# A change to a kernel

A Trainium2 kernel in raw Bass. Each change is traced through the code before it is run; then its result is given, and at the end why.

## The inputs

From the reference program:

~~~python
D_MODEL = 1024
BATCH = 1
SEQ = 256
DEPTH = 2
N_HEADS = 16
QK_NOPE_DIM = 64
QK_ROPE_DIM = 32
QK_DIM = QK_NOPE_DIM + QK_ROPE_DIM
V_HEAD_DIM = 64
Q_LORA_RANK = 384
KV_LORA_RANK = 256
ROPE_THETA = 10000.0
Q_BLOCK = 128
HYENA_WIDTH = 1024
HYENA_ORDER = 2
SHORT_CONV_WIDTH = 3
FILTER_EMB_DIM = 33
FILTER_HIDDEN = 64
DECAY_TARGET = 1e-2
FAST_DECAY_PCT = 0.3
SLOW_DECAY_PCT = 1.5
N_EXPERTS = 16
EC_CAPACITY_FACTOR = 2
EXPERT_FF = 1408
N_BRANCHES = 2
RMS_EPS = 1e-6
COL_Q = 0
COL_KV = COL_Q + Q_LORA_RANK
COL_KROPE = COL_KV + KV_LORA_RANK
COL_HYENA = COL_KROPE + QK_ROPE_DIM
COL_GATE = COL_HYENA + (HYENA_ORDER + 1) * HYENA_WIDTH
IN_COLS = COL_GATE + N_BRANCHES * D_MODEL
kernel_name = "hybrid_mla_hyena_ec_moe_encoder"
~~~

The reference program's inputs, by name, type and shape:

~~~text
x: float32 [1, 256, 1024]
norm1_w: float32 [2, 1024]
w_in: float32 [2, 1024, 5792]
q_a_norm_w: float32 [2, 384]
w_q_b: float32 [2, 384, 1536]
kv_a_norm_w: float32 [2, 256]
w_kv_b: float32 [2, 256, 2048]
q_norm_w: float32 [2, 96]
k_norm_w: float32 [2, 96]
short_conv_w: float32 [2, 3, 3072]
short_conv_b: float32 [2, 3072]
filt_w1: float32 [2, 33, 64]
filt_b1: float32 [2, 64]
filt_freq1: float32 [2, 64]
filt_w2: float32 [2, 64, 64]
filt_b2: float32 [2, 64]
filt_freq2: float32 [2, 64]
filt_w3: float32 [2, 64, 2048]
filt_skip: float32 [2, 2, 1024]
w_attn_branch: float32 [2, 1024, 1024]
w_hyena_branch: float32 [2, 1024, 1024]
w_out: float32 [2, 1024, 1024]
norm2_w: float32 [2, 1024]
router_w: float32 [2, 1024, 16]
expert_w_gate: float32 [2, 16, 1024, 1408]
expert_w_up: float32 [2, 16, 1024, 1408]
expert_w_down: float32 [2, 16, 1408, 1024]
~~~

## The kernel

This version passes the check below. Parts that the changes do not touch are left out, as marked.

~~~python
from contextlib import ExitStack
import concourse.bass as bass
from concourse import mybir
F32 = mybir.dt.float32
ALU = mybir.AluOpType
ACT = mybir.ActivationFunctionType
AX = mybir.AxisListType
ds = bass.ds
P = 128
D, S, DEPTH = 1024, 256, 2
SB, DB = S // P, D // P
NH, NOPE, ROPE, VD = 16, 64, 32, 64
# ... lines 13 to 17 left out
E, FF = 16, 1408
CAP = 2 * S // E
GROUP = P // CAP
NG = E // GROUP
CT = P // CAP
FT = FF // CT
KF = [P, P, FT - 2 * P]
NF = 384
HW = 512
EPS = 1e-6
FREE = 1
# ... lines 29 to 38 left out
C_ID, C_F, C_IF = 0, 128, 128 + SB * NF
# ... lines 40 to 42 left out
C_ONES = C_IOTA + P
C_FEAT = C_ONES + 1
C_EPS = C_FEAT + S
C_N = C_EPS + 1
# ... lines 47 to 50 left out
PI_BELOW = 3.1415925
V_N1, V_QA, V_KVA = 0, DB, DB + QB
# ... lines 53 to 60 stand in the diff
          filt12, filt3, w_gate, w_up, w_down, out):
    with ExitStack() as ctx:
        def sb(name, cols):
            return ctx.enter_context(nc.sbuf_tensor(name, [P, cols], F32))
        def sem(name):
            return ctx.enter_context(nc.semaphore(name))
        ring = sb("ring", 2 * SLOT)
        R = sb("region", 12 * 1024)
        xt = sb("x", SB * D)
        xnT_t = sb("xnT", DB * S)
        uT_t = sb("uT", 24 * S)
        aT_t = sb("attnT", DB * S)
        W = sb("work", 3072)
        cst = sb("consts", C_N)
        vec = sb("vec", V_N)
        fvec = sb("fvec", W_N)
        qkw = sb("qkw", 2 * QK)
        small = sb("small", 340)
        ps_t = ctx.enter_context(nc.psum_tensor("ps", [P, 8, 512], F32))
        def bank(b, n=512, off=0, rows=P, row0=0):
            return ps_t[row0:row0 + rows, b, off:off + n]
# ... lines 82 to 85 left out
        uT = uT_t[:, :].rearrange("p (c s) -> p c s", s=S)
        aT = aT_t[:, :].rearrange("p (i s) -> p i s", s=S)
        xn = R[:, 0:SB * D].rearrange("p (b d) -> p b d", b=SB)
        q_t = R[:, 0:SB * NH * QK].rearrange("p (b c) -> p b c", b=SB)
        q4 = R[:, 0:SB * NH * QK].rearrange("p (b h c) -> p b h c", b=SB, h=NH)
# ... lines 91 to 102 stand in the diff
        lat = W[:, 0:SB * LAT].rearrange("p (b c) -> p b c", b=SB)
        latT = W[:, SB * LAT:SB * LAT + 5 * S].rearrange("p (i s) -> p i s", s=S)
# ... lines 105 to 112 stand in the diff
        gm_t = W[:, 1024:2048].rearrange("p (t c) -> p t c", t=2)
        qsq = uT_t[:, 3072:6144].rearrange("p (b h c) -> p b h c", b=SB, h=NH)
# ... lines 115 to 119 left out
        o_sb = uT_t[:, 1024:2048]
        pick = uT_t[:, 2048:2304].rearrange("p (b c) -> p b c", b=SB)
# ... lines 122 to 137 stand in the diff
        ssqk = small[:, 12:76]
        rqk = small[:, 76:140]
# ... lines 140 to 146 left out
        kt = small[:, 286:288]
        hsum, hinv, hskip = small[:, 288:304], small[:, 304:320], small[:, 320:336]
# ... lines 149 to 155 stand in the diff
            a = UNIT0 + unit_slot(n) * UNIT
            return ring[:, a:a + UNIT]
        def unit8(n):
            return unit(n).rearrange("p (i c) -> p i c", i=DB)
        wkv = unit(0).rearrange("p (i c) -> p i c", i=KVB)
# ... lines 161 to 172 stand in the diff
        aff_dve affT_psum pos_dve pos_psum
# ... lines 174 to 184 stand in the diff
                    if n == 0:
                        sp.wait_ge(s["kv_psum"], (L + 1) * 8)
                    elif n < 7:
                        sp.wait_ge(s["proj_psum"], L * 24 + 4 * n)
                    elif n < 15:
                        sp.wait_ge(s["branch_psum"], L * 8 + (4 if n < 11 else 8))
                    else:
                        sp.wait_ge(s["wout_psum"], L * 4 + 2 * (n - 14))
                sp.wait_ge(s["post_dve"], L * 4 + FREE)
                sp.dma_start(vec[:, :], vecs[L]).then_inc(s["vec_in"], 16)
                sp.dma_start(qkw[:, :], qkw_in[ds(L, 1), :].to_broadcast([P, 2 * QK])).then_inc(s["qkw_in"], 16)
                sp.wait_ge(s["gate_done"], L * E + FREE)
                sp.dma_start(ring[:, 0:M2AT], w_lat[L]).then_inc(s["wlat_in"], 16)
# ... lines 198 to 206 stand in the diff
                    if n == 3:
                        sp.wait_ge(s["q_psum"], (L + 1) * 6)
                    if n >= RING:
                        unit_is_used(n - RING)
                    sp.dma_start(unit(n), units_in[L, n]).then_inc(unit_in[unit_slot(n)], 16)
                def load_gate(e):
                    sp.dma_start(wg, w_gate[L * E + e].rearrange("(i p) f -> p i f", p=P)).then_inc(s["wg_in"], 16)
                def load_up(e):
                    sp.dma_start(wu, w_up[L * E + e].rearrange("(i p) f -> p i f", p=P)).then_inc(s["wu_in"], 16)
                def load_down(e):
                    w = w_down[L * E + e].rearrange("(j f) d -> f j d", j=CT)
                    sp.dma_start(wd[:, :, 0, :], w[0:P]).then_inc(s["wd_in"], 16)
# ... lines 219 to 229 stand in the diff
                    sp.wait_ge(s["up_done"], L * E + e + FREE)
                    load_up(e)
                    sp.wait_ge(s["o_psum"], L * E + e + FREE)
                    load_down(e)
# ... lines 234 to 239 stand in the diff
                pool.wait_ge(s["qkw_scaled"], L + 1)
# ... lines 241 to 245 left out
        @block.tensor
# ... lines 247 to 252 stand in the diff
                pe.wait_ge(s["consts_in"], 16)
                pe.wait_ge(s["xn_ready"], L + 1)
                for b in range(4):
                    for c in range(4):
# ... lines 257 to 266 stand in the diff
                for t in range(SB):
# ... lines 268 to 275 left out
                def next_block():
# ... lines 277 to 281 left out
                    if b >= 2:
                        pe.wait_ge(s["conv_dve"], L * 24 + b - 1)
# ... lines 284 to 287 left out
                def half_block(b, k):
                    n, j = 1 + b // 4, b % 4
                    for i in range(4 * k, 4 * k + 4):
                        m = mm(bank(b % 2, S), unit8(n)[:, i, j * P:(j + 1) * P], xnT[:, i],
                               start=i == 0, stop=i == DB - 1)
# ... lines 293 to 301 stand in the diff
                    for t in range(SB):
# ... lines 303 to 305 left out
                pe.wait_ge(s["wqb_in"], 16 * (L + 1))
                pe.wait_ge(s["latT_dve"], 2 * (L + 1))
                pe.wait_ge(s["latT_act"], L + 1)
                for g in range(6):
                    t, c = g // 3, g % 3
                    if g >= 4:
                        pe.wait_ge(s["conv_dve"], L * 24 + g - 3)
# ... lines 313 to 331 left out
                for h in range(NH + 1):
# ... lines 333 to 358 left out
                    if h >= 1:
                        pe.wait_ge(s["pT_dve"], L * NH + g + 1)
                        if g % 2 == 0 and g >= 2:
                            pe.wait_ge(s["oT_act"], L * (NH // 2) + g // 2)
                        for kb in range(SB):
# ... lines 364 to 400 stand in the diff
                        pe.wait_ge(s["post_dve"], L * 4 + it - 1 + FREE)
# ... lines 402 to 431 left out
                for i in range(DB):
                    c, j = i // 4, i % 4
                    for g in range(4):
# ... lines 435 to 442 left out
                        src = (xnT, xnT, aT, uT)[g]
# ... lines 444 to 465 left out
                pe.wait_ge(s["fvec_in"], 16 * (L + 1))
                pe.wait_ge(s["xn2T_dve"], 2 * (L + 1))
                pe.wait_ge(s["xn2T_act"], 2 * (L + 1))
                for i in range(DB):
# ... lines 470 to 480 stand in the diff
                m.then_inc(s["affT_psum"], 1)
                pe.wait_ge(s["consts_in"], 16)
                pe.wait_ge(s["pos_dve"], L + 1)
# ... lines 484 to 490 stand in the diff
                    for i in range(DB):
# ... lines 492 to 495 left out
                    pe.wait_ge(s["xs_dve"], L * NG + g + 1 + FREE)
                    for q in range(GROUP):
                        n = L * E + g * GROUP + q
                        for w, b, arrived, read, done in ((wg, 2, "wg_in", "sil_act", "gate_done"),
                                                          (wu, 3, "wu_in", "hid_dve", "up_done")):
                            pe.wait_ge(s[arrived], 16 * n + 16)
                            pe.wait_ge(s[read], n + FREE)
# ... lines 503 to 515 left out
                        pe.wait_ge(s["wd_in"], 48 * n + 48)
                        pe.wait_ge(s["hT_dve"], n + 1)
                        pe.wait_ge(s["o_act"], n + FREE)
                        pe.wait_ge(s["o_dve"], n + FREE)
                        for c in range(2):
                            for b in range(3):
                                for j in range(CT):
                                    m = mm(bank(c, rows=CAP, row0=CAP * j),
# ... lines 524 to 529 stand in the diff
                            if k == 0:
                                pe.wait_ge(s["o_act"], n + 1 + FREE)
                            if k == 1:
                                pe.wait_ge(s["o_dve"], n + 1 + FREE)
# ... lines 534 to 539 stand in the diff
            def conv(L, b):
                ch = uT_block(b)
# ... lines 542 to 547 stand in the diff
            for n in ("sil_act", "o_act"):
                act.sem_inc(s[n], FREE)
            with act.Fori(0, DEPTH) as L:
                act.wait_ge(s["x_dve"], L * E * 4 + FREE)
                for t in range(SB):
                    af(W[:, t * D:(t + 1) * D], x3[:, t], ACT.Square, accum_out=n1[:, t:t + 1])
                act.drain()
                af(n1[:, 2:4], n1[:, 0:2], ACT.Sqrt, bias=eps, scale=1.0 / D).then_inc(s["norm1_rms"], 1)
                act.wait_ge(s["vec_in"], 16 * (L + 1))
                for b in (1, 3):
                    act.wait_ge(s["xnT_psum"], L * 4 + b + 1)
# ... lines 559 to 566 stand in the diff
                    af(uT_t[:, t * KSC + QR:t * KSC + QR + KVR], bank(4 + 2 * t, KVR), ACT.Square,
                       accum_out=lr[:, 2 + t:3 + t])
                act.drain()
                af(lr[:, 4:6], lr[:, 0:2], ACT.Sqrt, bias=eps, scale=1.0 / QR)
                af(lr[:, 6:8], lr[:, 2:4], ACT.Sqrt, bias=eps, scale=1.0 / KVR).then_inc(s["lat_rms"], 1)
                conv(L, 0)
                act.wait_ge(s["latT_psum"], L * 3 + 2)
# ... lines 574 to 581 stand in the diff
                    act.wait_ge(s["q_psum"], L * 6 + g + 1)
                    af(qsq_flat[:, g * 512:(g + 1) * 512], bank((3 + g) % 7), ACT.Square)
                    af(q_t[:, t, c * 512:(c + 1) * 512], bank((3 + g) % 7), ACT.Copy).then_inc(s["q_act"], 1)
                for t in range(SB):
                    act.wait_ge(s["kv_dve"], L * 8 + 4 * t + 2)
                    af(ksq[:, t], k4[:, t, :, 0:NOPE], ACT.Square).then_inc(s["ksq_act"], 1)
# ... lines 588 to 590 left out
                af(rqk[:, :], ssqk[:, :], ACT.Sqrt, bias=eps, scale=1.0 / QK).then_inc(s["qkrms_act"], 1)
# ... lines 592 to 594 left out
                for h in range(NH + 1):
                    if h < NH:
                        act.wait_ge(s["qkT_psum"], L * NH + h + 1)
                        af(qkT[0:QK, h % 2], bank(2, rows=QK), ACT.Copy).then_inc(s["qkT_act"], 1)
# ... lines 599 to 605 left out
                    if h >= 1 and h % 2 == 0:
# ... lines 607 to 627 stand in the diff
                        m = af(z_t[:, it % 2, t], bank(t), ACT.Copy)
# ... lines 629 to 631 left out
                for it in range(4):
# ... lines 633 to 636 left out
                    af(prod2[64:128, 2], prod2[0:64, 1], ACT.Copy).then_inc(s["shift_act"], 1)
                for i in range(DB):
# ... lines 639 to 641 left out
                    af(sg[:, i % 2], bank(2 * (i % 2)), ACT.Sigmoid).then_inc(s["sig_act"], 1)
# ... lines 643 to 645 left out
                act.drain()
                af(n2[:, 2:4], n2[:, 0:2], ACT.Sqrt, bias=eps, scale=1.0 / D).then_inc(s["norm2_rms"], 1)
                act.wait_ge(s["fvec_in"], 16 * (L + 1))
                for b in (1, 3):
                    act.wait_ge(s["xn2T_psum"], L * 4 + b + 1)
# ... lines 651 to 663 stand in the diff
                    act.wait_ge(s["gselT_psum"], n + 1)
# ... lines 665 to 670 stand in the diff
            recip, copy, reduce = nc.vector.reciprocal, nc.vector.tensor_copy, nc.vector.tensor_reduce
            def conv(L, b):
# ... lines 673 to 675 left out
                stt(uT[:, ch, 1:S], bank(pb, S - 1), vec[:, V_CW + ch:V_CW + ch + 1], uT[:, ch, 1:S],
                    ALU.mult, ALU.add)
# ... lines 678 to 688 stand in the diff
                ts(turns, turns, ROUND, None, ALU.subtract)
                dve.drain()
                src = a
                for part in TWO_PI_PARTS:
                    stt(rest, turns, -part, src, ALU.mult, ALU.add)
                    dve.drain()
                    src = rest
                ts(rest, rest, PI_BELOW, -PI_BELOW, ALU.min, ALU.max).then_inc(s["arg_dve"], 1)
            def rope(T, A, B, cos, sin, swap=None):
                tt(A, T, cos, ALU.mult)
                tt(B[:, :, 0], T[:, :, 1], sin, ALU.mult)
                tt(B[:, :, 1], T[:, :, 0], sin, ALU.mult)
# ... lines 701 to 706 stand in the diff
                dve.wait_ge(s["norm1_rms"], L + 1)
                recip(n1[:, 0:2], n1[:, 2:4])
                dve.drain()
# ... lines 710 to 712 left out
                dve.wait_ge(s["vec_in"], 16 * (L + 1))
                for b in (0, 2):
                    dve.wait_ge(s["xnT_psum"], L * 4 + b + 1)
# ... lines 716 to 722 stand in the diff
                recip(lr[:, 0:4], lr[:, 4:8])
                dve.drain()
# ... lines 725 to 733 left out
                dve.wait_ge(s["latT_psum"], L * 3 + 3)
# ... lines 735 to 741 stand in the diff
                krA2 = small[:, 204:268].rearrange("p (b c) -> p b c", b=SB)
                tt(krA2, kraw, kraw, ALU.mult)
                tt(kr2, kraw, qkw[:, QK + NOPE:2 * QK].unsqueeze(1).to_broadcast([P, SB, ROPE]), ALU.mult)
                dve.drain()
                reduce(kss, krA2, AX.X, ALU.add)
                dve.drain()
# ... lines 748 to 750 left out
                for g in range(8):
                    t, c = g // 4, g % 4
                    dve.wait_ge(s["kv_psum"], L * 8 + g + 1)
                    src = bank((3 + g % 6) % 7)
# ... lines 755 to 793 left out
                for h in range(NH + 1):
                    g = h - 1
                    if h >= 1:
# ... lines 797 to 799 left out
                        dve.drain()
# ... lines 801 to 808 left out
                    if h >= 1:
                        dve.wait_ge(s["pT_psum"], L * NH + g + 1)
# ... lines 811 to 849 stand in the diff
                    tt(prod[:, 1], bank(3), sp_[1], ALU.mult)
                    tt(prod[:, 3], bank(3), sp_[0], ALU.mult)
                    tt(prod2[:, 0], bank(4), sp_[2], ALU.mult)
                    tt(prod2[:, 1], bank(4), sp_[3], ALU.mult).then_inc(s["prod_dve"], 1)
                def spectrum(it):
                    dve.drain()
# ... lines 856 to 900 left out
                dve.drain()
# ... lines 902 to 904 left out
                dve.wait_ge(s["fvec_in"], 16 * (L + 1))
                for b in (0, 2):
                    dve.wait_ge(s["xn2T_psum"], L * 4 + b + 1)
                    for i in (2 * b, 2 * b + 1):
                        m = ts(aT[:, i], bank(b, S, (i % 2) * S), fvec[:, W_N2 + i:W_N2 + i + 1], None, ALU.mult)
# ... lines 910 to 915 stand in the diff
                dve.wait_ge(s["lexp_act"], L + 1)
                recip(lmax[:, 2:4], lmax[:, 2:4])
                dve.drain()
# ... lines 919 to 924 stand in the diff
                for _ in range(CAP // 8):
                    nc.vector.max(top8, work)
                    dve.drain()
                    nc.vector.match_replace(work, top8, work, -1.0)
                    dve.drain()
                ts(picked, work, 0.0, None, ALU.is_lt)
                dve.drain()
                nc.vector.tensor_tensor_scan(rank, picked, picked, 0.0, ALU.add, ALU.max)
                dve.drain()
                tt(ptok, rank, picked, ALU.mult)
                dve.drain()
                ts(ptok, ptok, 1.0, None, ALU.subtract).then_inc(s["pos_dve"], 1)
# ... lines 937 to 943 stand in the diff
                               pos[:, t, ds(g * GROUP, GROUP)].unsqueeze(2).to_broadcast([P, GROUP, CAP]),
                               ALU.is_equal)
                    m.then_inc(s["pick_dve"], 1)
                    dve.wait_ge(s["xs_psum"], L * NG + g + 1)
# ... lines 948 to 952 left out
                    for q in range(GROUP):
# ... lines 954 to 959 left out
                        dve.wait_ge(s["sil_act"], n + 1 + FREE)
                        dve.wait_ge(s["up_done"], n + 1 + FREE)
                        tt(hid_e, sil, bank(3, FT), ALU.mult).then_inc(s["hid_dve"], 1)
                        dve.wait_ge(s["hT_psum"], n + 1)
                        copy(hT[:, 0:2 * P], bank(5, 2 * P))
                        copy(hT[0:KF[2], 2 * P:3 * P], bank(5, P, 2 * P, rows=KF[2])).then_inc(s["hT_dve"], 1)
                        dve.wait_ge(s["o_psum"], n + 1 + FREE)
                        copy(o_sb[:, 512:1024], bank(1)).then_inc(s["o_dve"], 1)
                        for k in range(4):
                            t, c = k // 2, k % 2
# ... lines 970 to 975 stand in the diff
    th = np.pi * (2 * k + 1) / NF
# ... lines 977 to 992 left out
    pos = np.arange(S, dtype=f32)
# ... lines 994 to 1002 left out
    decay = np.exp(-tau[:, None] * delta[None]).astype(f32)
    decay = np.ascontiguousarray(decay.reshape(SB, P, D).transpose(1, 0, 2))
    return c, decay
def kernel(**inputs):
# ... lines 1007 to 1010 left out
    def cols(v):
# ... lines 1012 to 1023 stand in the diff
    kv0, rope0, hy0 = QR, QR + KVR, QR + KVR + ROPE
# ... lines 1025 to 1028 left out
    def half(w, c0):
        return w[..., c0:c0 + HW].reshape(DEPTH, P, UNIT)
    w_a, w_h, w_o = k_major(a["w_attn_branch"]), k_major(a["w_hyena_branch"]), k_major(a["w_out"])
    for c in range(2):
        units += [half(w_in, hy0 + p * D + c * HW) for p in range(3)]
# ... lines 1034 to 1047 stand in the diff
    nc = bacc.Bacc("TRN2", target_bir_lowering=False, num_devices=1)
    arrays, args = {}, []
# ... lines 1050 to 1057 left out
~~~

## The check

Each version is built for the chip and then run in the instruction-level simulator with its race detector on. The run must end, and the outputs must be finite and agree with the reference within bounds. A version can fail by a data race, a semaphore race, a deadlock, NaN or inf, wrong values, a read of memory that it has not written, or a refusal by the build. The simulator fills memory that was never written with NaN and refuses most reads of bytes that still belong to an earlier tile. The race detector takes semaphore waits and drains, with what follows from them, as order. Queue order serves between TensorE's matmuls and transposes, except in the row-tile case below; on another engine it does not order a compute instruction's write after an earlier compute instruction's read, whatever the distance. It also counts as data races, when nothing orders them, two engines on one PSUM bank and 32-partition quadrant, reads included; two matmuls from different row tiles of one tiling mode into one bank and quadrant; and two Pool instructions in which different Q7 cores both read or both write the same 16 partitions, the cores being counted from each operand's start partition. A wait on an engine's compute instruction covers its earlier compute instructions. Most reads of SBUF or PSUM bytes last written under another tensor's name are refused, padding included.

## Change 1, to the kernel above

~~~diff
--- before.py
+++ after.py
@@ -53,8 +53,7 @@
 V_CW = V_KVA + KVB
 V_CB = V_CW + 3 * 24
 V_SKIP = V_CB + 24
-V_FB1 = V_SKIP + 16
-V_N = V_FB1 + 4
+V_N = V_SKIP + 16
 W_N2, W_RT = 0, DB
 W_N = DB + DB * E
 def build(nc, x_in, vecs, fvecs, qkw_in, consts_in, decay_in, w_lat, w_q_b, units_in,
@@ -91,12 +90,6 @@
         k0 = SB * NH * QK
         k4 = R[:, k0:2 * k0].rearrange("p (b h c) -> p b h c", b=SB, h=NH)
         v_t = R[:, 2 * k0:2 * k0 + SB * D].rearrange("p (b c) -> p b c", b=SB)
-        w3 = R[0:64, 8192:8192 + 2048]
-        w12 = R[0:64, 10240:10432]
-        h2T = R[0:64, 10432:10432 + S]
-        h1T = R[0:64, 10688:10688 + S]
-        rr = R[0:64, 10944:10944 + 768]
-        habs = R[:, 10688:11712]
         spec = R[:, 0:8192].rearrange("p (n b c) -> p n b c", n=2, b=4)
         z_t = R[:, 8192:10240].rearrange("p (h b c) -> p h b c", h=2, b=SB)
         prod = R[:, 10240:12288].rearrange("p (k c) -> p k c", k=4)
@@ -105,8 +98,17 @@
         p_t = W[:, 0:1024].rearrange("p (t b k) -> p t b k", t=2, b=SB)
         pT_t = W[:, 1024:2048].rearrange("p (t b k) -> p t b k", t=2, b=SB)
         qkT = W[:, 2048:3072].rearrange("p (t c) -> p t c", t=2)
+        w3 = aT_t[0:64, :]
         decay = W[:, 0:2048].rearrange("p (b c) -> p b c", b=SB)
+        w12 = W[0:64, 2048:2244]
+        w12v = W[0:64, 2240:2244]
+        rr = W[0:64, 2244:3012]
+        h1T = uT_t[0:64, 0:S]
+        h2T = uT_t[0:64, 5264:5264 + S]
         hflt = W[:, 2048:3072].rearrange("p (b c) -> p b c", b=SB)
+        habs = uT_t[:, 3904:4928]
+        spec_out = uT_t[:, 5520:5520 + HW]
+        spec_first = R[:, 8192:8192 + 3 * HW].rearrange("p (f c) -> p f c", f=3)
         yT_t = W[:, 0:1536].rearrange("p (b c) -> p b c", b=3)
         prod2 = W[:, 1536:3072].rearrange("p (b c) -> p b c", b=3)
         sg = W[:, 0:1024].rearrange("p (t c) -> p t c", t=2)
@@ -122,16 +124,17 @@
         gsel = uT_t[:, 2304:2560].rearrange("p (b c) -> p b c", b=SB)
         gselT = uT_t[:, 2560:2816]
         sil = uT_t[:, 2816:2816 + FT]
-        hid_e = uT_t[:, 3200:3200 + FT]
-        hT = uT_t[:, 3584:3584 + 3 * P]
-        lgT = uT_t[0:E, 4096:4096 + S]
-        work = uT_t[0:E, 4352:4352 + S]
-        rank = uT_t[0:E, 4608:4608 + S]
-        picked = uT_t[0:E, 4864:4864 + S]
-        ptok = uT_t[0:E, 5120:5120 + S]
-        top8 = uT_t[0:E, 5376:5384]
-        aff = uT_t[:, 5400:5400 + SB * E].rearrange("p (b e) -> p b e", b=SB)
-        pos = uT_t[:, 5440:5440 + SB * E].rearrange("p (b e) -> p b e", b=SB)
+        hid_e = uT_t[:, 3168:3168 + FT]
+        hT = uT_t[:, 3520:3520 + 3 * P]
+        lgT = uT_t[0:E, 3904:3904 + S]
+        work = uT_t[0:E, 4160:4160 + S]
+        rank = uT_t[0:E, 4416:4416 + S]
+        picked = uT_t[0:E, 4672:4672 + S]
+        ptok = uT_t[0:E, 4928:4928 + S]
+        top8 = uT_t[0:E, 5184:5192]
+        aff = uT_t[:, 5200:5200 + SB * E].rearrange("p (b e) -> p b e", b=SB)
+        pos_flat = uT_t[:, 5232:5232 + SB * E]
+        pos = pos_flat.rearrange("p (b e) -> p b e", b=SB)
         ones = cst[:, C_ONES:C_ONES + 1]
         n1 = small[:, 0:4]
         lr = small[:, 4:12]
@@ -149,7 +152,6 @@
         krB = uT_t[:, 2600:2664].rearrange("p (b t c) -> p b t c", b=SB, t=2)
         qsq_rows = uT_t[:, 3072:6144].rearrange("p (r c) -> p r c", c=QK)
         ksq_rows = aT_t[:, :].rearrange("p (r c) -> p r c", c=NOPE)
-        pos_flat = uT_t[:, 5440:5440 + SB * E]
         m1 = ring[:, 0:M2AT].rearrange("p (i c) -> p i c", i=DB)
         m2 = ring[:, M2AT:M2AT + QB * NH * QK].rearrange("p (i c) -> p i c", i=QB)
         def unit(n):
@@ -161,12 +163,13 @@
         wg = ring[:, 0:SLOT].rearrange("p (i f) -> p i f", i=DB)
         wu = ring[:, SLOT:2 * SLOT].rearrange("p (i f) -> p i f", i=DB)
         wd = R[:, :].rearrange("p (j b d) -> p j b d", j=CT, b=3)
-        names = """x_in consts_in vec_in fvec_in qkw_in filt_in decay_in wlat_in wqb_in wg_in wu_in wd_in out_done
+        spec_dram = nc.dram_tensor("spectra", (4, 3, P, HW), F32, kind="Internal").ap()
+        names = """x_in consts_in vec_in fvec_in qkw_in w12_in filt_in wlat_in wqb_in wg_in wu_in wd_in out_done
         norm1_rms xn_ready xnT_psum xnT_dve xnT_act lat_psum lat_rms lat_ready latT_psum latT_dve latT_act
         filt_psum arg_dve sin_act q_psum q_act kv_psum kv_dve ksq_act qkss_dve qkrms_act qw_pool qkw_scaled qk_ready
         proj_psum conv_act conv_dve
         qkT_psum qkT_act score_psum max_dve exp_act p_dve pT_psum pT_dve pv_psum oT_act
-        f3_psum h_dve habs_act dft_psum hsum_psum spec_dve swap_act
+        f3_psum h_dve habs_act dft_psum hsum_psum hsum_dve spec_dve
         zT_psum z_act zf_psum prod_dve shift_act yf_dve y_psum post_dve
         gate_psum branch_psum sig_act merged_dve
         wout_psum xmid_dve norm2_rms xn2_dve xn2T_psum xn2T_dve xn2T_act lgT_psum lgT_dve lg_psum lmax_dve lexp_act
@@ -174,11 +177,16 @@
         pick_dve xs_psum xs_dve gsel_dve gselT_psum gselT_act gate_done up_done sil_act hid_dve hT_psum hT_dve
         o_psum o_act o_dve y2_psum x_dve""".split()
         s = {n: sem(n) for n in names}
+        spec_stored = [sem(f"spec_stored{f}") for f in range(3)]
+        spec_in = [sem(f"spec_in{i}") for i in range(4)]
         unit_in = [sem(f"unit_in{i}") for i in range(RING)]
         block = ctx.enter_context(nc.Block())
         @block.sync
         def _(sp):
             sp.dma_start(cst[:, :], consts_in).then_inc(s["consts_in"], 16)
+            sp.dma_start(w12, filt12[0]).then_inc(s["w12_in"], 16)
+            sp.dma_start(w3, filt3[0]).then_inc(s["filt_in"], 16)
+            sp.dma_start(decay, decay_in).then_inc(s["filt_in"], 16)
             sp.dma_start(x3, x_in.rearrange("a (b p) d -> p (a b) d", p=P)).then_inc(s["x_in"], 16)
             with sp.Fori(0, DEPTH) as L:
                 def unit_is_used(n):
@@ -198,9 +206,6 @@
                 sp.dma_start(m2, w_q_b[L].rearrange("(i p) c -> p i c", p=P)).then_inc(s["wqb_in"], 16)
                 sp.wait_ge(s["up_done"], L * E + FREE)
                 sp.dma_start(unit(0), units_in[L, 0]).then_inc(unit_in[unit_slot(0)], 16)
-                sp.wait_ge(s["o_psum"], L * E + FREE)
-                sp.dma_start(w12, filt12[L]).then_inc(s["filt_in"], 16)
-                sp.dma_start(w3, filt3[L]).then_inc(s["filt_in"], 16)
                 sp.wait_ge(s["xs_dve"], L * NG + FREE)
                 sp.dma_start(fvec[:, :], fvecs[L]).then_inc(s["fvec_in"], 16)
                 for n in range(1, NU):
@@ -219,11 +224,15 @@
                     sp.dma_start(wd[:, :, 1, :], w[P:2 * P]).then_inc(s["wd_in"], 16)
                     sp.dma_start(wd[0:KF[2], :, 2, :], w[2 * P:FT]).then_inc(s["wd_in"], 16)
                 sp.wait_ge(s["post_dve"], (L + 1) * 4 + FREE)
+                sp.dma_start(w12, filt12[L + 1]).then_inc(s["w12_in"], 16)
                 load_down(0)
                 unit_is_used(15)
                 load_gate(0)
                 unit_is_used(16)
                 load_up(0)
+                sp.wait_ge(s["lgT_psum"], L + 1)
+                sp.dma_start(w3, filt3[L + 1]).then_inc(s["filt_in"], 16)
+                sp.dma_start(decay, decay_in).then_inc(s["filt_in"], 16)
                 with sp.Fori(1, E) as e:
                     sp.wait_ge(s["gate_done"], L * E + e + FREE)
                     load_gate(e)
@@ -234,6 +243,8 @@
             sp.wait_ge(s["x_dve"], DEPTH * E * 4 + FREE)
             sp.dma_start(out.rearrange("a (b p) d -> p (a b) d", p=P), x3).then_inc(s["out_done"], 16)
             sp.wait_ge(s["out_done"], 16)
+            for f in range(3):
+                sp.wait_ge(spec_stored[f], 16 * 4 * (DEPTH + 1))
         @block.gpsimd
         def _(pool):
             with pool.Fori(0, DEPTH) as L:
@@ -247,6 +258,46 @@
         def _(pe):
             mm = nc.tensor.matmul
             tp = nc.tensor.transpose
+            def hidden_layer(layer, k):
+                if k == 0:
+                    pe.wait_ge(s["w12_in"], 16 * (layer + 1))
+                    pe.wait_ge(s["consts_in"], 16)
+                    mm(bank(7, S), w12[0:33, 0:P], cst[0:33, C_FEAT:C_FEAT + S],
+                       start=True, stop=True).then_inc(s["filt_psum"], 1)
+                else:
+                    pe.wait_ge(s["sin_act"], 2 * layer + 1)
+                    mm(bank(7, S), w12[:, 64:64 + P], h1T, start=True, stop=True).then_inc(s["filt_psum"], 1)
+            def filter_time(layer, g, b):
+                pe.wait_ge(s["filt_in"], 32 * (layer + 1))
+                pe.wait_ge(s["sin_act"], 2 * layer + 2)
+                pe.wait_ge(s["consts_in"], 16)
+                cols = ds(g * HW, HW)
+                for t in range(SB):
+                    m = mm(bank(b + t), h2T[:, t * P:(t + 1) * P], w3[:, cols], start=True, stop=True)
+                m.then_inc(s["f3_psum"], 1)
+            def filter_block(f, b):
+                for t in range(SB):
+                    m = mm(bank(b), cst[:, C_F + t * NF + f * P:C_F + t * NF + (f + 1) * P],
+                           hflt[:, t], start=t == 0, stop=t == SB - 1)
+                m.then_inc(s["dft_psum"], 1)
+            def filter_sums(fit, b):
+                pe.wait_ge(s["habs_act"], fit + 1)
+                for j in range(4):
+                    for t in range(SB):
+                        m = mm(bank(b, 1, j), habs[:, t * HW + j * P:t * HW + (j + 1) * P], ones,
+                               start=t == 0, stop=t == SB - 1)
+                m.then_inc(s["hsum_psum"], 1)
+            hidden_layer(0, 0)
+            hidden_layer(0, 1)
+            for g in range(4):
+                if g >= 1:
+                    pe.wait_ge(s["hsum_dve"], g)
+                filter_time(0, g, 0)
+                pe.wait_ge(s["h_dve"], g + 1)
+                for f in range(3):
+                    filter_block(f, 2 + f)
+                filter_sums(g, 5)
+            pe.wait_ge(s["hsum_dve"], 4)
             for n in ("gate_done", "up_done", "o_psum"):
                 pe.sem_inc(s[n], FREE)
             with pe.Fori(0, DEPTH) as L:
@@ -257,10 +308,6 @@
                         i, t = 2 * b + c // 2, c % 2
                         m = tp(bank(b, P, c * P), xn[:, t, i * P:(i + 1) * P], ident)
                     m.then_inc(s["xnT_psum"], 1)
-                pe.wait_ge(s["consts_in"], 16)
-                pe.wait_ge(s["filt_in"], 32 * (L + 1))
-                mm(bank(7, S), w12[0:33, 0:P], cst[0:33, C_FEAT:C_FEAT + S],
-                   start=True, stop=True).then_inc(s["filt_psum"], 1)
                 pe.wait_ge(s["wlat_in"], 16 * (L + 1))
                 pe.wait_ge(s["xnT_dve"], 2 * (L + 1))
                 pe.wait_ge(s["xnT_act"], 2 * (L + 1))
@@ -293,9 +340,6 @@
                     return m
                 next_block()()
                 next_block()()
-                pe.wait_ge(s["consts_in"], 16)
-                pe.wait_ge(s["sin_act"], 2 * L + 1)
-                mm(bank(7, S), w12[:, 64:64 + P], h1T, start=True, stop=True).then_inc(s["filt_psum"], 1)
                 pe.wait_ge(s["lat_ready"], L + 1)
                 for i in range(5):
                     c0 = i * P if i < QB else QR + ROPE + (i - QB) * P
@@ -364,37 +408,6 @@
                             m = mm(bank(7, S, rows=VD, row0=VD * (g % 2)), v_t[:, kb, g * VD:(g + 1) * VD],
                                    pT_t[:, g % 2, kb], start=kb == 0, stop=kb == SB - 1)
                         m.then_inc(s["pv_psum"], 1)
-                pe.wait_ge(s["conv_dve"], (L + 1) * 24)
-                pe.wait_ge(s["oT_act"], (L + 1) * (NH // 2))
-                def filter_time(it):
-                    n, c = it // 2, it % 2
-                    if it == 0:
-                        pe.wait_ge(s["sin_act"], 2 * L + 2)
-                    if it >= 2:
-                        pe.wait_ge(s["h_dve"], L * 4 + it - 1)
-                    for t in range(SB):
-                        m = mm(bank(2 * (it % 2) + t), h2T[:, t * P:(t + 1) * P],
-                               w3[:, n * D + c * HW:n * D + (c + 1) * HW], start=True, stop=True)
-                    m.then_inc(s["f3_psum"], 1)
-                filter_time(0)
-                for it in range(4):
-                    if it < 3:
-                        filter_time(it + 1)
-                    pe.wait_ge(s["h_dve"], L * 4 + it + 1)
-                    if it >= 1:
-                        pe.wait_ge(s["spec_dve"], L * 16 + 4 * it)
-                    for f in range(3):
-                        for t in range(SB):
-                            m = mm(bank(5 + f), cst[:, C_F + t * NF + f * P:C_F + t * NF + (f + 1) * P],
-                                   hflt[:, t], start=t == 0, stop=t == SB - 1)
-                    m.then_inc(s["dft_psum"], 1)
-                    pe.wait_ge(s["habs_act"], L * 4 + it + 1)
-                    for j in range(4):
-                        for t in range(SB):
-                            m = mm(bank(4, 1, j), habs[:, t * HW + j * P:t * HW + (j + 1) * P], ones,
-                                   start=t == 0, stop=t == SB - 1)
-                    m.then_inc(s["hsum_psum"], 1)
-                pe.wait_ge(s["spec_dve"], (L + 1) * 16)
                 def to_spectrum(it):
                     n, c = it // 2, it % 2
                     if it >= 2:
@@ -470,11 +483,13 @@
                     m = mm(bank(4, S, rows=E), fvec[:, W_RT + i * E:W_RT + (i + 1) * E], aT[:, i],
                            start=i == 0, stop=i == DB - 1)
                 m.then_inc(s["lgT_psum"], 1)
+                hidden_layer(L + 1, 0)
                 pe.wait_ge(s["consts_in"], 16)
                 pe.wait_ge(s["lgT_dve"], L + 1)
                 for t in range(SB):
                     m = tp(bank(5, E, t * E), lgT[:, t * P:(t + 1) * P], ident[0:E, 0:E])
                 m.then_inc(s["lg_psum"], 1)
+                hidden_layer(L + 1, 1)
                 pe.wait_ge(s["aff_dve"], L + 1)
                 for t in range(SB):
                     m = tp(bank(6, P, t * P, rows=E), aff[:, t], ident)
@@ -484,7 +499,9 @@
                 for t in range(SB):
                     m = tp(bank(7, E, t * E), ptok[:, t * P:(t + 1) * P], ident[0:E, 0:E])
                 m.then_inc(s["pos_psum"], 1)
-                with pe.Fori(0, NG) as g:
+                with pe.Fori(0, 2) as order, pe.Fori(0, 2) as half:
+                    g = order * 2 + half
+                    fit = (L + 1) * 4 + g
                     pe.wait_ge(s["pick_dve"], L * NG + g + 1)
                     pe.wait_ge(s["o_act"], L * E + g * GROUP + FREE)
                     pe.wait_ge(s["o_dve"], L * E + g * GROUP + FREE)
@@ -524,6 +541,11 @@
                                            hT[0:KF[b], b * P + CAP * j:b * P + CAP * (j + 1)],
                                            wd[0:KF[b], j, b, c * 512:(c + 1) * 512], start=b == 0, stop=b == 2)
                         m.then_inc(s["o_psum"], 1)
+                        if q == 1:
+                            pe.wait_ge(s["h_dve"], fit + 1)
+                        elif q == 2:
+                            pe.wait_ge(s["hsum_dve"], fit + 1)
+                        pe.wait_ge(s["spec_dve"], fit * 3 + max(q - 1, 0))
                         pe.wait_ge(s["gselT_act"], n + 1)
                         for k in range(4):
                             t, c = k // 2, k % 2
@@ -534,6 +556,15 @@
                             pe.wait_ge(s["x_dve"], n * 4 + max(k - 1, 0) + FREE)
                             mm(bank(6 + k % 2), gselT[:, t * P:(t + 1) * P], o_sb[:, c * 512:(c + 1) * 512],
                                start=True, stop=True).then_inc(s["y2_psum"], 1)
+                        pe.wait_ge(s["x_dve"], n * 4 + 4 + FREE)
+                        if q == 0:
+                            filter_time(L + 1, g, 6)
+                        else:
+                            if q == 1:
+                                pe.wait_ge(s["h_dve"], fit + 1)
+                            filter_block(q - 1, 6)
+                        if q == 1:
+                            filter_sums(fit, 7)
         @block.scalar
         def _(act):
             af = nc.scalar.activation
@@ -542,6 +573,21 @@
                 act.wait_ge(s["proj_psum"], L * 24 + b + 1)
                 af(uT[:, ch], bank(b % 2, S), ACT.Identity, bias=vec[:, V_CB + ch:V_CB + ch + 1],
                    scale=vec[:, V_CW + 24 + ch:V_CW + 25 + ch]).then_inc(s["conv_act"], 1)
+            def sine(layer, k):
+                act.wait_ge(s["arg_dve"], 2 * layer + k + 1)
+                af((h1T, h2T)[k], rr[:, 2 * S:3 * S], ACT.Sin).then_inc(s["sin_act"], 1)
+            def magnitude(fit):
+                act.wait_ge(s["h_dve"], fit + 1)
+                af(habs, W[:, 2048:3072], ACT.Abs).then_inc(s["habs_act"], 1)
+            def store_spectrum(fit, g, f, src):
+                act.wait_ge(s["spec_dve"], fit * 3 + f + 1)
+                act.dma_start(spec_dram[g, f], src).then_inc(spec_stored[f], 16)
+            sine(0, 0)
+            sine(0, 1)
+            for g in range(4):
+                magnitude(g)
+                for f in range(3):
+                    store_spectrum(g, g, f, spec_first[:, f])
             act.wait_ge(s["x_in"], 16)
             act.wait_ge(s["consts_in"], 16)
             eps = cst[:, C_EPS:C_EPS + 1]
@@ -559,8 +605,6 @@
                     for i in (2 * b, 2 * b + 1):
                         m = af(xnT[:, i], bank(b, S, (i % 2) * S), ACT.Copy, scale=vec[:, V_N1 + i:V_N1 + i + 1])
                     m.then_inc(s["xnT_act"], 1)
-                act.wait_ge(s["arg_dve"], 2 * L + 1)
-                af(h1T, rr[:, 2 * S:3 * S], ACT.Sin).then_inc(s["sin_act"], 1)
                 act.wait_ge(s["lat_psum"], L + 1)
                 for t in range(SB):
                     af(uT_t[:, t * KSC:t * KSC + QR], bank(3 + 2 * t, QR), ACT.Square, accum_out=lr[:, t:t + 1])
@@ -574,8 +618,6 @@
                 af(latT[:, 2], bank(3, S), ACT.Copy, scale=vec[:, V_QA + 2:V_QA + 3])
                 af(latT[:, 3], bank(3, S, S), ACT.Copy, scale=vec[:, V_KVA:V_KVA + 1]).then_inc(s["latT_act"], 1)
                 conv(L, 1)
-                act.wait_ge(s["arg_dve"], 2 * L + 2)
-                af(h2T, rr[:, 2 * S:3 * S], ACT.Sin).then_inc(s["sin_act"], 1)
                 qsq_flat = uT_t[:, 3072:6144]
                 for g in range(6):
                     t, c = g // 3, g % 3
@@ -607,21 +649,13 @@
                         g = h - 1
                         act.wait_ge(s["pv_psum"], L * NH + g + 1)
                         af(aT[:, g // 2], bank(7, S), ACT.Copy).then_inc(s["oT_act"], 1)
-                act.dma_start(decay, decay_in).then_inc(s["decay_in"], 16)
-                def abs_h(it):
-                    act.wait_ge(s["h_dve"], L * 4 + it + 1)
-                    if it >= 1:
-                        act.wait_ge(s["hsum_psum"], L * 4 + it)
-                    af(habs, W[:, 2048:3072], ACT.Abs).then_inc(s["habs_act"], 1)
-                abs_h(0)
+                for f in range(3):
+                    act.wait_ge(spec_stored[f], 16 * 4 * (L + 1))
                 for it in range(4):
-                    n, c = it // 2, it % 2
-                    if it < 3:
-                        abs_h(it + 1)
-                    act.wait_ge(s["spec_dve"], L * 16 + 4 * it + 1)
-                    cs = slice(c * HW, (c + 1) * HW)
-                    af(spec[0:64, n, 3, cs], spec[64:128, n, 2, cs], ACT.Copy)
-                    af(spec[64:128, n, 3, cs], spec[0:64, n, 2, cs], ACT.Copy).then_inc(s["swap_act"], 1)
+                    n, cs = it // 2, slice(it % 2 * HW, (it % 2 + 1) * HW)
+                    act.dma_start(spec[:, n, 0:3, cs], spec_dram[it].rearrange("f p c -> p f c")).then_inc(spec_in[it], 16)
+                    act.dma_start(spec[0:64, n, 3, cs], spec_dram[it, 2, 64:128]).then_inc(spec_in[it], 16)
+                    act.dma_start(spec[64:128, n, 3, cs], spec_dram[it, 2, 0:64]).then_inc(spec_in[it], 16)
                 def z_out(it):
                     act.wait_ge(s["zT_psum"], L * 4 + it + 1)
                     for t in range(SB):
@@ -651,13 +685,18 @@
                     for i in (2 * b, 2 * b + 1):
                         m = af(aT[:, i], bank(b, S, (i % 2) * S), ACT.Copy, scale=fvec[:, W_N2 + i:W_N2 + i + 1])
                     m.then_inc(s["xn2T_act"], 1)
+                sine(L + 1, 0)
                 act.wait_ge(s["lmax_dve"], L + 1)
                 for t in range(SB):
                     m = af(aff[:, t], bank(5, E, t * E), ACT.Exp, bias=lmax[:, t:t + 1],
                            accum_out=lmax[:, 2 + t:3 + t])
                 m.then_inc(s["lexp_act"], 1)
-                with act.Fori(0, E) as e:
-                    n = L * E + e
+                sine(L + 1, 1)
+                with act.Fori(0, 2) as order, act.Fori(0, 2) as half:
+                  g = order * 2 + half
+                  fit = (L + 1) * 4 + g
+                  for q in range(GROUP):
+                    n = L * E + g * GROUP + q
                     act.wait_ge(s["gate_done"], n + 1 + FREE)
                     act.wait_ge(s["hid_dve"], n + FREE)
                     af(sil, bank(2, FT), ACT.Silu).then_inc(s["sil_act"], 1)
@@ -665,6 +704,10 @@
                     af(gselT, bank(4, S), ACT.Copy).then_inc(s["gselT_act"], 1)
                     act.wait_ge(s["o_psum"], n + 1 + FREE)
                     af(o_sb[:, 0:512], bank(0), ACT.Copy).then_inc(s["o_act"], 1)
+                    if q == 0:
+                        magnitude(fit)
+                    else:
+                        store_spectrum(fit, g, q - 1, spec_out)
         @block.vector
         def _(dve):
             tt, ts, stt = nc.vector.tensor_tensor, nc.vector.tensor_scalar, nc.vector.scalar_tensor_tensor
@@ -678,11 +721,11 @@
                 dve.drain()
                 stt(uT[:, ch, 0:S - 1], bank(pb, S - 1, 1), vec[:, V_CW + 48 + ch:V_CW + 49 + ch],
                     uT[:, ch, 0:S - 1], ALU.mult, ALU.add).then_inc(s["conv_dve"], 1)
-            def sine_argument(L, k):
-                dve.wait_ge(s["filt_psum"], 2 * L + k + 1)
+            def sine_argument(layer, k):
+                dve.wait_ge(s["filt_psum"], 2 * layer + k + 1)
                 a, turns, rest = (rr[:, i * S:(i + 1) * S] for i in range(3))
-                c = V_FB1 + 2 * k
-                ts(a, bank(7, S, rows=64), vec[0:64, c:c + 1], vec[0:64, c + 1:c + 2], ALU.add, ALU.mult)
+                c = 2 * k
+                ts(a, bank(7, S, rows=64), w12v[:, c:c + 1], w12v[:, c + 1:c + 2], ALU.add, ALU.mult)
                 dve.drain()
                 ts(turns, a, 1.0 / TWO_PI, ROUND, ALU.mult, ALU.add)
                 dve.drain()
@@ -701,6 +744,27 @@
                 dve.drain()
                 tt(T[:, :, 0], A[:, :, 0], B[:, :, 0], ALU.subtract)
                 tt(T[:, :, 1], A[:, :, 1], B[:, :, 1], ALU.add)
+            def decayed(layer, fit, b, cs):
+                dve.wait_ge(s["f3_psum"], fit + 1)
+                dve.wait_ge(s["filt_in"], 32 * (layer + 1))
+                for t in range(SB):
+                    m = tt(hflt[:, t], bank(b + t), decay[:, t, cs], ALU.mult)
+                m.then_inc(s["h_dve"], 1)
+            def sums(fit, g, b):
+                dve.wait_ge(s["hsum_psum"], fit + 1)
+                copy(hsum[:, ds(g * 4, 4)], bank(b, 4))
+                recip(hinv[:, ds(g * 4, 4)], bank(b, 4)).then_inc(s["hsum_dve"], 1)
+            dve.wait_ge(s["w12_in"], 16)
+            sine_argument(0, 0)
+            sine_argument(0, 1)
+            for g in range(4):
+                decayed(0, g, 0, slice(g % 2 * HW, (g % 2 + 1) * HW))
+                for f in range(3):
+                    dve.wait_ge(s["dft_psum"], 3 * g + f + 1)
+                    if g >= 1:
+                        dve.wait_ge(spec_stored[f], 16 * g)
+                    copy(spec_first[:, f], bank(2 + f)).then_inc(s["spec_dve"], 1)
+                sums(g, g, 5)
             for n in ("post_dve", "xs_dve", "x_dve", "hid_dve", "o_dve"):
                 dve.sem_inc(s[n], FREE)
             with dve.Fori(0, DEPTH) as L:
@@ -716,7 +780,6 @@
                     for i in (2 * b, 2 * b + 1):
                         m = ts(xnT[:, i], bank(b, S, (i % 2) * S), vec[:, V_N1 + i:V_N1 + i + 1], None, ALU.mult)
                     m.then_inc(s["xnT_dve"], 1)
-                sine_argument(L, 0)
                 dve.wait_ge(s["qkw_in"], 16 * (L + 1))
                 ts(qkw[:, 0:QK], qkw[:, 0:QK], QK ** -0.5, None, ALU.mult).then_inc(s["qkw_scaled"], 1)
                 dve.wait_ge(s["lat_rms"], L + 1)
@@ -735,7 +798,6 @@
                 ts(latT[:, 4], bank(4, S), vec[:, V_KVA + 1:V_KVA + 2], None, ALU.mult).then_inc(s["latT_dve"], 1)
                 conv(L, 0)
                 conv(L, 1)
-                sine_argument(L, 1)
                 dve.wait_ge(s["consts_in"], 16)
                 kraw = lat[:, :, QR:QR + ROPE]
                 kr2 = small[:, 140:204].rearrange("p (b c) -> p b c", b=SB)
@@ -811,39 +873,13 @@
                         copy(W[:, 1024 + 512 * (g % 2):1536 + 512 * (g % 2)], bank(5 + g % 2)).then_inc(s["pT_dve"], 1)
                     if h < NH:
                         conv(L, next(blocks))
-                def decayed(it):
-                    if it == 0:
-                        dve.wait_ge(s["decay_in"], 16 * (L + 1))
-                    else:
-                        dve.wait_ge(s["dft_psum"], L * 4 + it)
-                        dve.wait_ge(s["habs_act"], L * 4 + it)
-                    dve.wait_ge(s["f3_psum"], L * 4 + it + 1)
-                    c = it % 2
-                    for t in range(SB):
-                        m = tt(hflt[:, t], bank(2 * (it % 2) + t), decay[:, t, c * HW:(c + 1) * HW], ALU.mult)
-                    m.then_inc(s["h_dve"], 1)
-                decayed(0)
-                for it in range(4):
-                    n, c = it // 2, it % 2
-                    cs = slice(c * HW, (c + 1) * HW)
-                    if it < 3:
-                        decayed(it + 1)
-                    dve.wait_ge(s["dft_psum"], L * 4 + it + 1)
-                    for f in (2, 0, 1):
-                        copy(spec[:, n, f, cs], bank(5 + f)).then_inc(s["spec_dve"], 1)
-                    dve.wait_ge(s["hsum_psum"], L * 4 + it + 1)
-                    k = n * DB + 4 * c
-                    copy(hsum[:, k:k + 4], bank(4, 4)).then_inc(s["spec_dve"], 1)
-                    dve.drain()
-                    recip(hinv[:, k:k + 4], hsum[:, k:k + 4])
-                    tt(hskip[:, k:k + 4], hsum[:, k:k + 4], vec[:, V_SKIP + k:V_SKIP + k + 4], ALU.mult)
-                    dve.drain()
+                tt(hskip, hsum, vec[:, V_SKIP:V_SKIP + 2 * DB], ALU.mult)
                 def products(it):
                     n, c = it // 2, it % 2
                     cs = slice(c * HW, (c + 1) * HW)
                     dve.drain()
                     dve.wait_ge(s["zf_psum"], L * 4 + it + 1)
-                    dve.wait_ge(s["swap_act"], L * 4 + it + 1)
+                    dve.wait_ge(spec_in[it], 48 * (L + 1))
                     sp_ = [spec[:, n, f, cs] for f in range(4)]
                     tt(prod[:, 0], bank(2), sp_[0], ALU.mult)
                     tt(prod[:, 2], bank(2), sp_[1], ALU.mult)
@@ -910,6 +946,8 @@
                     m.then_inc(s["xn2T_dve"], 1)
                 dve.wait_ge(s["lgT_psum"], L + 1)
                 copy(lgT, bank(4, S, rows=E)).then_inc(s["lgT_dve"], 1)
+                dve.wait_ge(s["w12_in"], 16 * (L + 2))
+                sine_argument(L + 1, 0)
                 dve.wait_ge(s["lg_psum"], L + 1)
                 reduce(lmax[:, 0:2], bank(5, SB * E).rearrange("p (t e) -> p t e", t=SB), AX.X, ALU.max,
                        negate=True).then_inc(s["lmax_dve"], 1)
@@ -919,6 +957,7 @@
                 for t in range(SB):
                     m = ts(aff[:, t], aff[:, t], lmax[:, 2 + t:3 + t], None, ALU.mult)
                 m.then_inc(s["aff_dve"], 1)
+                sine_argument(L + 1, 1)
                 dve.wait_ge(s["affT_psum"], L + 1)
                 copy(work, bank(6, S, rows=E))
                 dve.drain()
@@ -937,7 +976,9 @@
                 dve.wait_ge(s["pos_psum"], L + 1)
                 copy(pos_flat, bank(7, SB * E))
                 dve.drain()
-                with dve.Fori(0, NG) as g:
+                with dve.Fori(0, 2) as order, dve.Fori(0, 2) as half:
+                    g = order * 2 + half
+                    fit = (L + 1) * 4 + g
                     for t in range(SB):
                         m = tt(pick[:, t].rearrange("p (q c) -> p q c", q=GROUP),
                                cst[:, C_IOTA:C_IOTA + P].rearrange("p (q c) -> p q c", q=GROUP),
@@ -970,6 +1011,14 @@
                             dve.wait_ge(s["y2_psum"], n * 4 + k + 1)
                             xc = x3[:, t, c * 512:(c + 1) * 512]
                             tt(xc, xc, bank(6 + k % 2), ALU.add).then_inc(s["x_dve"], 1)
+                        if q == 0:
+                            decayed(L + 1, fit, 6, ds(half * HW, HW))
+                        else:
+                            dve.wait_ge(s["dft_psum"], fit * 3 + q)
+                            dve.wait_ge(spec_stored[(q - 2) % 3], 16 * fit if q == 1 else 16 * (fit + 1))
+                            copy(spec_out, bank(6)).then_inc(s["spec_dve"], 1)
+                        if q == 1:
+                            sums(fit, g, 7)
 def constants():
     import numpy as np
     k = np.arange(NF // 2)[:, None]
@@ -1012,12 +1061,9 @@
         return v.reshape(DEPTH, -1, P).transpose(0, 2, 1)
     def k_major(w):
         return w.reshape(DEPTH, -1, P, w.shape[-1]).transpose(0, 2, 1, 3)
-    small = np.zeros((DEPTH, P, 4), np.float32)
-    for i, name in enumerate(("filt_b1", "filt_freq1", "filt_b2", "filt_freq2")):
-        small[:, 0:64, i] = a[name]
     vecs = np.concatenate([cols(a["norm1_w"]), cols(a["q_a_norm_w"]), cols(a["kv_a_norm_w"]),
                            cols(a["short_conv_w"].reshape(DEPTH, -1)), cols(a["short_conv_b"]),
-                           cols(a["filt_skip"].reshape(DEPTH, -1)), small], 2)
+                           cols(a["filt_skip"].reshape(DEPTH, -1))], 2)
     fvecs = np.concatenate([cols(a["norm2_w"]), k_major(a["router_w"]).reshape(DEPTH, P, -1)], 2)
     qkw = np.concatenate([a["q_norm_w"], a["k_norm_w"]], 1)
     w_in = k_major(a["w_in"])
@@ -1034,14 +1080,18 @@
     for c in range(2):
         units += [half(w_in, gate0 + c * HW), half(w_in, gate0 + D + c * HW), half(w_a, c * HW), half(w_h, c * HW)]
     units += [half(w_o, 0), half(w_o, HW)]
-    filt12 = np.zeros((DEPTH, 64, 192), np.float32)
+    filt12 = np.zeros((DEPTH, 64, 196), np.float32)
+    for i, name in enumerate(("filt_b1", "filt_freq1", "filt_b2", "filt_freq2")):
+        filt12[:, :, 192 + i] = a[name]
     filt12[:, 0:33, 0:64] = a["filt_w1"]
     filt12[:, :, 64:128] = a["filt_w2"]
+    filt12 = np.concatenate([filt12, filt12[:1]])
+    filt3 = np.concatenate([a["filt_w3"], a["filt_w3"][:1]])
     consts, decay = constants()
     feed = {
         "x_in": a["x"], "vecs": vecs, "fvecs": fvecs, "qkw": qkw, "consts": consts, "decay": decay,
         "w_lat": w_lat, "w_q_b": a["w_q_b"], "units": np.stack(units, 1), "filt12": filt12,
-        "filt3": a["filt_w3"],
+        "filt3": filt3,
         "w_gate": a["expert_w_gate"].reshape(DEPTH * E, D, FF), "w_up": a["expert_w_up"].reshape(DEPTH * E, D, FF),
         "w_down": a["expert_w_down"].reshape(DEPTH * E, FF, D),
     }
~~~

### Trace

1. Hunks in order.
 - Layout: `V_FB1` goes. `w3` moves to `aT_t`; `w12`, `w12v`, `rr` to W 2048:3012; `h1T`, `h2T`, `habs`, `spec_out` to uT 0:256, 5264:5520, 3904:4928, 5520:6032; `spec_first` to R 8192:9728. MoE scratch in uT shifts.
 - Semaphores: `w12_in`, `hsum_dve`, `spec_stored[3]`, `spec_in[4]` arrive; `decay_in`, `swap_act` go. DRAM `spec_dram` appears.
 - Sync: prologue loads; in the loop, `w12` after `post_dve`, `w3` and `decay` after `lgT_psum`; final waits on `spec_stored`.
 - PE: prologue filters on banks 7, 0, 1, 2-4, 5; hidden layers between router steps; filter work on banks 6 and 7 inside the expert loop.
 - ACT: `sine`, `magnitude`, `store_spectrum`; spectrum reload after attention.
 - DVE: `decayed`, `sums`, spectrum copies.
 - Host: 196-column `filt12`, one extra layer of `filt12` and `filt3`.

2. Shapes. `w12` is 196 columns, 2048:2244; `w12v` is 2240:2244, matching host columns 192:196. `w12[:, 64:192]` has `filt_w2` and then zeros, so the second matmul is defined. Index L+1 reaches 2, and the host concatenates one more row. `w3` is 2048 columns, the width of `aT_t` (8 × 256). The last uT byte range, 6032, is inside 6144. With FT=352, `sil` ends at 3168, `hid_e` at 3520, `hT` at 3904: no overlap.

3. Prologue, g=0. PE waits `w12_in`, writes bank 7; DVE reads it, ACT writes `h1T`; PE's second layer waits `sin_act` 1. `filter_time` writes banks 0 and 1, DVE writes `hflt`, PE transforms to banks 2-4, ACT writes `habs`, PE sums into bank 5, DVE posts `hsum_dve`. For g=1 PE waits `hsum_dve` 1, which follows the DVE reads of banks 0-5. Is `hflt` rewritten while ACT reads it for `habs`? DVE had waited `hsum_psum`, itself behind `habs_act`. Closed. `spec_first[:, f]` at g≥1 waits `spec_stored[f]` ≥ 16g. Closed.

4. The g=3 prologue stores are still in flight when layer 0 begins. They read R 8192:9728. `xn`, `q_t`, `k4` and `v_t` end at 8192, and ACT waits `spec_stored` ≥ 64 before `z_t` is written at 8192. No conflict.

5. Router stage, bank 7. `hidden_layer(L+1,0)` comes after PE waited `xn2T_dve` and `xn2T_act`, which cover earlier readers. The second layer waits `sin_act`, behind `arg_dve`, behind DVE's read. The `pos` transposes wait `pos_dve`, issued after DVE's second sine read. Ordered.

6. Expert loop counts, with fit=4 (L=0, g=0). q=0: PE waits `spec_dve` 12, exactly the prologue's 12 copies; then `filter_time` into 6 and 7 after `x_dve` n*4+4+FREE. DVE `decayed` posts `h_dve` 5; ACT `magnitude` posts `habs_act` 5. q=1: PE waits `h_dve` 5 before reusing 6 and 7, `filter_block(0,6)`, `filter_sums(4,7)`. DVE waits `dft_psum` 13, `spec_stored[2]` ≥ 64, copies `spec_out`, then sums. ACT stores f=0 after `spec_dve` 13. q=2: PE waits `hsum_dve` 5 and `spec_dve` 13; DVE waits `spec_stored[0]` ≥ 80 before overwriting `spec_out`. q=3: `spec_dve` 14 and `spec_stored[1]` ≥ 80. Every count has a producer earlier in its queue, so no cycle appears.

7. The single `spec_out` buffer: each DVE rewrite waits for the preceding store. The last store of each layer is different: at g=3, q=3, ACT issues `act.dma_start(spec_dram[g, f], src).then_inc(spec_stored[f], 16)` with f=2, and DVE's wait for it, `spec_stored[(q - 2) % 3]` with q=1, comes only in the next layer's expert loop. Does something else touch uT 5520:6032 before that?

8. Layer 1 on ACT. `qsq_flat = uT_t[:, 3072:6144]`, and `af(qsq_flat[:, g * 512:(g + 1) * 512], bank((3 + g) % 7), ACT.Square)` writes 5120:5632 at g=4 and 5632:6144 at g=5. Both overlap `spec_out` 5520:6032. The store of layer 0's final f=2 spectrum reads those bytes.

9. Which waits lie between? ACT: `x_dve` 65, `vec_in`, `xnT_psum`, `lat_psum`, `latT_psum`, `proj_psum`, `q_psum`. `x_dve` 65 is posted by DVE before the q=3 copy into `spec_out`, so it is earlier than the store altogether. The other producers are PE and vector loads. `spec_stored` is new in this change, so no unchanged left-out line can wait on it; all its waits are printed. They are: DVE prologue, DVE expert loop, ACT's `for f in range(3): act.wait_ge(spec_stored[f], 16 * 4 * (L + 1))` and Sync at the end. ACT's stands after the attention loop, later than the Square. With L=1 it asks for 128, reached by the very store in question, but too late for `qsq`.

10. Does ACT queue order or `act.drain()` cover it? The store runs on DMA engines, and the Trainium skill's DMA page makes the completion semaphore the ordering an author has; `act.drain()` waits for ACT's own work, not for this store. The Square runs on ACT after the DMA is only issued. No semaphore carries the DMA's read into the Square's history. Conv writes into uT blocks 21 to 23 would come under the same doubt; `uT_block` is left out.

11. Remaining places, briefly. `decay` in W 0:2048: the next layer's ACT Square waits `x_dve`, after `decayed` on DVE. `w3` in `aT`: read by PE before `q_psum`, which precedes `ksq`. `hflt` versus `latT`: ACT and DVE wait `latT_psum`, later on PE. The reload writes R after `pv_psum` of the last head, behind PE's reads. DRAM: next stores follow DVE's `spec_in` waits through `spec_dve`. `habs` over `lgT` and `work`: ACT waits `h_dve`, behind those DVE uses. These are ordered.

12. Weighing. Nothing printed points to a build refusal, a stalled count, or wrong data before layer 1. The unordered pair is the layer-0 final store's read of `spec_out` against layer 1's `qsq` Square at g=4. In practice the DMA probably ends long before, so values would likely be right, but the detector needs an order and none exists on any schedule. Forecast: a data race reported in SBUF, in layer 1.

Verdict before the run: it fails with a data race (chance of passing: 7 in 100).

### Result

The version failed with a data race.

~~~text
RaceCondition: Single-core race (core 0)
WRITE(uT) without proper synchronization with prior op READ(uT) that updates spec_stored2 to 128, but this WRITE only waited on spec_stored2 >= 112. The prior op is SDMA packets on HWDGE queue of Activation (qActDynamicHW) engines 0,1,2,3,4,5,6,7,8,9,10,11,12,13,14,15 (#35 on engine 0).
Prior Instruction I-2882 : ACT DMACopy out=[dt.float32@spectra_set:R[Activation_tmp_2880][[512, 128], [1, 512]], R64[Activation_bcreg1_lo:Activation_bcreg1_hi]] in=[dt.float32@uT_set+5520:[[6144, 128], [1, 512]], R64[Activation_bcreg1_lo:Activation_bcreg1_hi]] queue=qActDynamicHW mode=Copy oob_is_err=True cce_op=AluOpType.bypass single_packet=False ant_dge_precooked=True  update:S[spec_stored2]+=16
Current Instruction I-2454 : ACT Activation wait:S[q_psum]>=R[Activation_tmp_2451] out=[dt.float32@uT_set+5120:[[6144, 128], [1, 512]]] in=[dt.float32@ps_set:[[4096, 128], [1, 512]], 0, 1, 0] func=ActivationFunctionType.Square 
~~~

## Trying a fix

Steps 7 to 9 found it. I-2882 is the f=2 store that takes `spec_stored2` to 128; I-2454 is the `qsq_flat` Square at g=4. The 112 is DVE's last `16 * fit`, with fit=7. ACT's wait for 128 must precede every layer-1 write of uT, likely conv included.

~~~diff
--- before.py
+++ after.py
@@ -596,4 +596,6 @@
             with act.Fori(0, DEPTH) as L:
                 act.wait_ge(s["x_dve"], L * E * 4 + FREE)
+                for f in range(3):
+                    act.wait_ge(spec_stored[f], 16 * 4 * (L + 1))
                 for t in range(SB):
                     af(W[:, t * D:(t + 1) * D], x3[:, t], ACT.Square, accum_out=n1[:, t:t + 1])
@@ -650,6 +652,4 @@
                         act.wait_ge(s["pv_psum"], L * NH + g + 1)
                         af(aT[:, g // 2], bank(7, S), ACT.Copy).then_inc(s["oT_act"], 1)
-                for f in range(3):
-                    act.wait_ge(spec_stored[f], 16 * 4 * (L + 1))
                 for it in range(4):
                     n, cs = it // 2, slice(it % 2 * HW, (it % 2 + 1) * HW)
~~~

The moved waits ask for 64 in layer 0 and 128 in layer 1. ACT has issued all those stores by then, so no cycle appears. `norm1_rms` now carries the stores' reads to DVE, and through it to PE and Pool. No store is issued before the reload, so the spectra in DRAM stay covered. The remaining risk is a second race in layer 1 or in left-out lines, which the first stop hid. Chance of passing: 80 in 100.

The patched version passed the check.

The pass confirms that the waits for 64 and 128, moved to the head of ACT's layer, order the stores before the Squares; it was not run on a chip. This cures the fault. It gives up the overlap of those stores with ACT's work from the norm1 Squares, which write `W`, to the first write of those columns, and with what the other engines do behind `norm1_rms`. "must precede every layer-1 write of uT" is too strong: of the writes of uT, only those to 5520:6032 need it. "likely conv included" was a guess at the left-out `uT_block`.

## Why change 1 failed

A later write by a compute engine may touch the DMA's source if it is ordered after a wait for that DMA's full completion count, on its own engine or on one that it has since waited for; queue order does not serve, even on the engine that issued the DMA. That follows from the Trainium skill's DMA page. In the kernel before the change the Squares at g=4 and g=5 needed no such wait, because no printed DMA read those columns: `spec_out` did not exist.

On a chip nothing orders the pair either. A delayed store would write squares of q into the spectrum; the long gap makes that unlikely (not run).

The trace in hindsight. The cause was reached rightly. Steps 7 to 10 decided it, and they hold: the last f=2 store, the overlap with `qsq_flat`, the list of waits, and the wait for 128 that came too late.

Step 10's doubt about conv writes rests on the left-out `uT_block`; the message does not name it. The result settles the Square at g=4. The patched version's pass agrees with the orders closed in step 11 as far as the detector goes.

To carry over. When a change lets a DMA read a scratch buffer that shares columns with other views, find the next writer of those columns across the loop's back edge, and check that it is ordered after a wait for the last store's full semaphore count, not the one before, whether its own engine made that wait or one that it waits for did.
